# A change to a kernel

A Trainium2 kernel in raw Bass. Each change is traced through the code before it is run; then its result is given, and at the end why.

## The inputs

From the reference program:

~~~python
D_MODEL = 1024
BATCH = 1
SEQ = 256
DEPTH = 1
N_MEM = 256
NORM_EPS = 1e-6
NEG_INF = -1e30
MIX_WIDTH = D_MODEL
MOBA_WIDTH = MIX_WIDTH // 2
RET_WIDTH = MIX_WIDTH - MOBA_WIDTH
MOBA_HEAD_DIM = 64
MOBA_HEADS = MOBA_WIDTH // MOBA_HEAD_DIM
MOBA_BLOCK = 256
MOBA_TOPK = 3
MOBA_Q_BLOCK = 32
ROPE_THETA = 500000.0
ROPE_DIM = MOBA_HEAD_DIM // 4
RET_HEADS = 4
RET_V_DIM = RET_WIDTH // RET_HEADS
RET_QK_DIM = RET_V_DIM // 2
RET_CHUNK = 128
RET_THETA = 10000.0
CROSS_HEADS = 4
CROSS_HEAD_DIM = D_MODEL // CROSS_HEADS
D_FF = -(-8 * D_MODEL // (3 * 256)) * 256
W_MQ = MOBA_WIDTH
W_MK = MOBA_WIDTH
W_MV = MOBA_WIDTH
W_RQ = RET_HEADS * RET_QK_DIM
W_RK = RET_HEADS * RET_QK_DIM
W_RV = RET_WIDTH
W_RG = RET_WIDTH
IN_PROJ_WIDTH = W_MQ + W_MK + W_MV + W_RQ + W_RK + W_RV + W_RG
DEPTH_2 = 2
Q_BLOCK = 128
D_FF_2 = 4 * D_MODEL
N_EVEN = (DEPTH_2 + 1) // 2
N_ODD = DEPTH_2 // 2
A_HEADS = 8
A_HEAD_DIM = 64
A_WIDTH = A_HEADS * A_HEAD_DIM
A_ROT_DIM = A_HEAD_DIM // 4
def setup_inputs(seed=0):
    out = dict(first_inputs(seed))
    for name, value in second_inputs(seed + 1).items():
        if name != "x":
            out[name + "_2"] = value
    return out
def setup_inputs(seed=0):
    import zlib
    import numpy as np
    out = dict(_drawn_inputs(seed))
    spreads = {}
    factors = {'norm_mix_pre_2': 2.751,
     'norm_mix_post_2': 4.777,
     'norm_ffn_pre_2': 4.437,
     'norm_ffn_post_2': 4.962,
     'odd_q_norm_2': 8.0,
     'odd_kv_norm_2': 6.608}
    for name, (base, spread) in spreads.items():
        noise = np.random.default_rng([zlib.crc32(name.encode()), seed]).standard_normal(out[name].shape)
        drawn = base * np.exp(spread * noise) if base else spread * noise
        out[name] = __import__('jax').numpy.asarray(drawn.astype(out[name].dtype))
    for name, factor in factors.items():
        out[name] = (out[name] * factor).astype(out[name].dtype)
    return out
~~~

## The kernel

This version passes the check below. Parts that the changes do not touch are left out, as marked.

~~~python
from contextlib import ExitStack
import concourse.bass as bass
import numpy as np
from concourse import mybir
F32 = mybir.dt.float32
F32R = mybir.dt.float32r
I32 = mybir.dt.int32
ALU = mybir.AluOpType
ACT = mybir.ActivationFunctionType
AX = mybir.AxisListType.X
P = 128
SEQ, D = 256, 1024
TT = SEQ // P
KC = D // P
# ... lines 15 to 28 left out
TURNED = len(PRE)
# ... lines 30 to 65 left out
LATENTS = 4 + 4 * 5
# ... lines 67 to 73 left out
def block_kernel(nc, A, out):
    with ExitStack() as ctx:
        def sb(name, shape, dt=F32):
            return ctx.enter_context(nc.sbuf_tensor(name, shape, dt))
        def sem(name):
            return ctx.enter_context(nc.semaphore(name))
# ... lines 80 to 85 left out
        hT_hi, hT_lo = hT[:, :, 0, :], hT[:, :, 1, :]
# ... lines 87 to 105 left out
        PS = ctx.enter_context(nc.psum_tensor("PS", [P, 8, 512], F32))
# ... lines 107 to 109 left out
        flat = work[:].rearrange("p a b -> p (a b)")
# ... lines 111 to 119 left out
        def acc(t, width=None):
# ... lines 121 to 136 left out
        acc_copied = sem("acc_copied")
        tb_ready = sem("tb_ready")
        tb_high = sem("tb_high")
        tb_free = [sem(f"tb_free{i}") for i in range(4)]
# ... lines 141 to 149 left out
        class Steps:
            def __init__(self, eng, s):
                self.eng, self.s, self.n = eng, s, 0
            def mark(self, ins):
                self.n += 1
                ins.then_inc(self.s, 1)
            def wait(self):
                self.eng.wait_ge(self.s, self.n)
            def link(self, ins):
                self.mark(ins)
                self.wait()
        def out_banks(a, t):
            return PS[:, a.out_bank + t, :] if a.H * a.dv == 512 else acc(t).rearrange("p a b -> p (a b)")
        class Attention:
            def __init__(self, name, heads, dv, scale, causal_blocks, q, k, v):
                self.H, self.dv, self.scale, self.q, self.k, self.v = heads, dv, scale, q, k, v
                self.masked = causal_blocks
                self.out_bank, self.score_bank, self.prob_bank = 0, 4, 6
                self.cols = [(0, P), (P, 3 * P)] if causal_blocks else [(0, 2 * P), (2 * P, 4 * P)]
                self.mask = [causal[:, P:2 * P], causal[:]]
                width = self.cols[1][1]
                scored = 3 * width if causal_blocks else 0
                def slots(at, count):
                    return [flat[:, at + i * width:at + (i + 1) * width] for i in range(count)]
                self.paired = causal_blocks and heads == 8
                if self.paired:
                    self.E, self.ET = slots(0, 4), slots(4 * width, 4)
                else:
                    self.S, self.E, self.ET = slots(0, 3), slots(scored, 3), slots(scored + 3 * width, 2)
# ... lines 179 to 189 stand in the diff
            return lambda head, a, b: [tile[:, head, a:b]]
        zeros = gT_hi[:, 0:2, :].rearrange("p c m -> p (c m)")
        tok1 = region(0, TT, 3072)
        qT1, kT1 = region(6144, 4, SEQ), region(7168, 4, SEQ)
        rkT = tok1[:, 0, 0:1024].rearrange("p (h m) -> p h m", m=SEQ)
        rqT = tok1[:, 1, 0:512].rearrange("p (c m) -> p c m", m=SEQ)
        decay = region(9216, 4, 2 * P)
        sil = tok1[:, :, 2560:3072]
        mem = h[:]
        mix = tok1[:, :, 1536:2560]
        k_tok, q_tok, v_tok = h[:], region(2048, TT, D), region(4096, TT, D)
        kT2, qT2 = region(6144, KC, SEQ), region(8192, KC, SEQ)
        moba = Attention("moba", 8, 64, 64**-0.5, True, half_rows(qT1), half_rows(kT1),
# ... lines 203 to 219 left out
        dsa = Attention("dsa", 8, 64, 64**-0.5, True, half_rows(qT3), half_rows(kT3),
                        lambda head, s: vg_tok[:, s, 64 * head:64 * head + 64])
        dsa.out_bank = 2
        dsa.mask = [keep[:, 0:P], keep[:, P:3 * P]]
# ... lines 224 to 230 left out
        dsa.score_bank, dsa.prob_bank = 6, 4
        ret_scores, ret_decayed, ret_out = sem("ret_scores"), sem("ret_decayed"), sem("ret_out")
# ... lines 233 to 244 left out
        def index_head(b, j):
            t, heads = (0, 4) if b < 4 else (1, 2)
            return 2 * (heads * ((b - 4 * t) // 2) + j) + b % 2
        class Mlp:
            def __init__(self, name, chunks, cols, up_name, down_name, gated, rows, after):
                self.rows, self.after = rows, after
                self.summed = sem(name + "_summed")
# ... lines 252 to 257 left out
                self.part = sem(name + "_part")
                self.hid = sem(name + "_hid")
                self.turned = sem(name + "_turned")
                self.high = sem(name + "_high")
# ... lines 262 to 264 left out
            def rows_of(self, tile, c, t):
                at = self.blocks if c == self.n - 1 else 0
# ... lines 267 to 276 left out
        def pair_rows_of(m, tile, c, p):
            at = (m.blocks if c == m.n - 1 else 0) + 2 * p
# ... lines 279 to 281 left out
        ALL, LOW, HIGH = slice(0, P), slice(0, 64), slice(64, P)
# ... lines 283 to 286 left out
        def padded_heads(tile, first=0):
            count = tile.shape[1]
            blocks = slice(first, first + count // 2)
# ... lines 290 to 300 left out
        def by_head(cols):
            heads = cols.rearrange("p (h s d) -> p h s d", s=2, d=64)
# ... lines 303 to 310 left out
        def tb_done(eng, n):
            eng.wait_ge(tb_free[n % 4], n // 4 + 1)
# ... lines 313 to 482 left out
        def _(act):
# ... lines 484 to 511 left out
            def high_banks(count, dst, bank=None):
                for i in range(count):
                    act.wait_ge(tb_ready, n["tb"] + 1)
                    d, blocks = dst(i)
                    act.activation(d, PS[:, 4 + n["tb"] % 4 if bank is None else bank, 0:blocks * P].rearrange("p (b m) -> p b m", m=P),
                                   ACT.Copy).then_inc(tb_high, 1)
                    n["tb"] += 1
# ... lines 519 to 528 left out
            def plain_banks(count, dst, parity=0):
                for i in range(count):
                    if parity is None or i % 2 == parity:
                        act.wait_ge(tb_ready, n["tb"] + 1)
                        for place, rows, blocks in dst(i):
                            ins = act.activation(place, bank_part(n["tb"], rows, blocks), ACT.Copy)
# ... lines 535 to 542 left out
            def evict(t, dsts, stat):
                wait_acc(t)
                scale = by_rows(stat(t))
                for dst, src in dsts(t):
                    ins = act.activation(dst, src, ACT.Copy, scale=scale)
                ins.then_inc(acc_copied, 1)
# ... lines 549 to 585 left out
            def half_rows(tile, chunk):
                return lambda i: (tile[:, chunk:chunk + 4, token_cols(i)], 4)
# ... lines 588 to 632 left out
            def attention(a, heads=None, splits=True):
                for hd in heads or range(a.H):
# ... lines 635 to 638 left out
                    if hd >= 3:
                        act.wait_ge(a.turned, hd - 2)
                    for t in range(TT):
                        if a.masked:
                            act.wait_ge(a.maxed, TT * hd + t + 1)
                        c0, c1 = a.cols[t]
                        src = a.S[hd % 3][:, c0:c1] if a.masked else PS[:, a.score_bank + hd % 2, c0:c1]
                        ins = act.activation(a.E[hd % 3][:, c0:c1], src, ACT.Exp, bias=a.nb[:, hd, t:t + 1],
                                             scale=-1.0 if a.masked else a.scale, accum_out=a.sums[:, hd, t:t + 1])
                    ins.then_inc(a.probs, 1)
            def exponentials(a, pair):
                for hd in (2 * pair, 2 * pair + 1):
                    for t in range(TT):
                        act.wait_ge(a.maxed, TT * hd + t + 1)
                        place = a.E[hd % 4][:, slice(*a.cols[t])]
                        ins = act.activation(place, place, ACT.Exp, bias=a.nb[:, hd, t:t + 1], scale=-1.0, accum_out=a.sums[:, hd, t:t + 1])
                    ins.then_inc(a.probs, 1)
# ... lines 656 to 664 stand in the diff
                return whole(lambda t: tile[:, t, :].rearrange("p (a b) -> p a b", b=512))
            def mlp(m):
                def part(c, it=None, tiles=range(TT)):
                    for t in tiles:
                        if t == 0:
                            act.wait_ge(m.up_done, c + 1 if it is None else it + (c + 1))
                        else:
# ... lines 672 to 674 left out
                        act.activation(part_tile[:, t, 0:256], m.up_bank[t][:, 0:256], ACT.Silu, scale=scale).then_inc(m.part, 1)
                def high(c, it=None):
                    for t in range(TT):
                        k = 2 * c + t + 1
                        act.wait_ge(m.turned, k if it is None else it * 2 + k)
                        act.activation(m.rows_of(gT_hi, c, t),
                                       m.turn_bank[t][:, 0:m.cols].rearrange("p (b m) -> p b m", m=P), ACT.Copy).then_inc(m.high, 1)
# ... lines 682 to 704 left out
            def squared_mlp(m):
                def first_part(t):
# ... lines 707 to 710 left out
                    act.activation(part_tile[:, t, :], m.up_bank[t], ACT.Relu).then_inc(m.part, 1)
                def first_high():
                    for t in range(TT):
                        act.wait_ge(m.turned, t + 1)
                        act.activation(m.rows_of(gT_hi, 0, t), m.turn_bank[t].rearrange("p (b m) -> p b m", m=P), ACT.Copy).then_inc(m.high, 1)
                def high(c, it=None):
                    for p in range(2):
# ... lines 718 to 721 left out
                        act.activation(pair_rows_of(m, gT_hi, c, p), hidT[:, 2 * p:2 * p + 2, :], ACT.Copy).then_inc(m.high, 1)
                def part(c, it=None):
                    for p in range(2):
# ... lines 725 to 729 left out
                        act.activation(sumT[:, 2 * p:2 * p + 2, :], pair_half(p, 1), ACT.Copy).then_inc(m.part, 1)
# ... lines 731 to 763 left out
            at = 0
# ... lines 765 to 792 left out
            values = rows2(tok1[:, :, 2048:3072])
# ... lines 794 to 807 left out
            exponentials(moba, 0)
            split_to(n["used"] + 1)
            for pair in range(2):
                exponentials(moba, pair + 1)
                copy_odd(moba, pair)
            split_to(n["used"] + 2)
            evict(0, rows2(k_tok), mem_rows)
            exponentials(moba, 3)
# ... lines 816 to 823 stand in the diff
            plain_banks(2, tiles2(kT2))
            high_banks(2, half_rows(hT_hi, 4))
            plain_banks(2, lambda i: tiles2(kT2)(2 + i))
            act.wait_ge(ret_ss, TT)
            boundary(0, 4, False)
            group(4, rows2(q_tok), lambda t: rows_stat(0, t))
# ... lines 830 to 851 left out
            act.activation(idx_raw, PS[0:80, 4 + n["tb"] % 4, 0:SEQ], ACT.Copy).then_inc(tb_free[n["tb"] % 4], 1)
            n["tb"] += 1
            act.wait_ge(tb_ready, n["tb"] + 1)
            for t in range(TT):
                scale = by_rows(even_rows(t))
                raw = PS[:, 4 + n["tb"] % 4, P * t:P * t + 80]
                for i in range(2):
                    act.activation(ki_tok[:, t, 64 * i:64 * i + 64], raw[:, 0:64], ACT.Copy, scale=scale).then_inc(idx_copied, 1)
                act.activation(wi[:, t, :], raw[:, 64:80], ACT.Copy, scale=scale).then_inc(idx_copied, 1)
            act.sem_inc(tb_free[n["tb"] % 4], 1)
# ... lines 862 to 866 left out
            def index_relu(first, last):
                for b in range(first, last):
                    act.wait_ge(tb_ready, n["tb"] + 1)
                    act.activation(INDEX_HOME[b], PS[:, 4 + n["tb"] % 4, :], ACT.Relu).then_inc(tb_free[n["tb"] % 4], 1)
# ... lines 871 to 894 left out
            exponentials(dsa, 0)
            split_to(n["used"] + 1)
            for pair in range(2):
                exponentials(dsa, pair + 1)
                copy_odd(dsa, pair)
            evict(0, rows2(vg_tok), even_rows)
            exponentials(dsa, 3)
            evict(1, rows2(vg_tok), even_rows)
            copy_odd(dsa, 2)
            for t in range(TT):
# ... lines 905 to 912 stand in the diff
            split_to(n["used"] + 3)
            n["used"] += 4
            e = n["used"]
            n["copied"] += TT
            def square_latents(t):
                wait_acc(t)
# ... lines 919 to 921 left out
            def high_queries(t):
                high_banks(1, lambda i: (hT_hi[:, 0:3, token_cols(t)], 3))
            def high_keys(t):
                high_banks(1, lambda i: (hT_hi[:, 3:5, token_cols(t)], 2))
# ... lines 926 to 937 left out
            def copy_keys(g):
                act.wait_ge(keys_done, 2 * g + 1)
                for place, bank in key_places(g, 0):
                    ins = act.activation(place, bank, ACT.Copy)
                ins.then_inc(keys_copied, 1)
            def copy_values(g):
                act.wait_ge(values_done, g + 1)
                act.activation(v4[:, 0, 512 * g:512 * g + 512], PS[:, 2, :], ACT.Copy).then_inc(values_copied[0], 1)
# ... lines 946 to 953 left out
            act.dma_start(kT4[64:96, 1:16, :], kT4[64:96, 0:1, :].to_broadcast([32, 15, SEQ])).then_inc(rope_spread, 16)
# ... lines 955 to 984 left out
        def _(dve):
            steps = Steps(dve, dve_step)
            n = {"split": 0, "tb": 0, "high": 0, "copied": 0, "used": 0}
            def split(u, it=None, some=range(KC)):
# ... lines 989 to 992 left out
                for part, cols in enumerate(pieces(u)):
# ... lines 994 to 1000 left out
                    if col is None:
                        ins = dve.tensor_tensor(lo, raw, hi, ALU.subtract)
                    elif FIRST["ukv"] <= u < FIRST["odd_out"]:
                        for low, source, high in zip(by_part(lo), by_head(raw), by_part(hi)):
                            ins = dve.scalar_tensor_tensor(out=low, in0=source, scalar=gcol[:, col + TURNED * k:col + TURNED * k + 1],
                                                           in1=high, op0=ALU.mult, op1=ALU.subtract)
                    else:
                        ins = dve.scalar_tensor_tensor(out=lo, in0=raw, scalar=gcol[:, col + TURNED * k:col + TURNED * k + 1], in1=hi,
                                                       op0=ALU.mult, op1=ALU.subtract)
                if len(pieces(u)) - 1 in some:
                    ins.then_inc(w_low, 1)
# ... lines 1012 to 1019 left out
            def low_banks(count, dst, bank=None):
                for i in range(count):
                    n["high"] += 1
                    dve.wait_ge(tb_high, n["high"])
                    hi, lo, blocks = dst(i)
                    dve.tensor_tensor(lo, PS[:, 4 + n["tb"] % 4 if bank is None else bank, 0:blocks * P].rearrange("p (b m) -> p b m", m=P),
                                      hi.bitcast(F32), ALU.subtract).then_inc(tb_free[n["tb"] % 4], 1)
                    n["tb"] += 1
            def low_half(hi, lo, t, half, bank=None):
                part = (slice(0, P), slice(4 * half, 4 * half + 4), token_cols(t))
# ... lines 1030 to 1034 left out
            def plain_banks(count, dst, parity=1):
                for i in range(count):
                    if i % 2 == parity:
                        dve.wait_ge(tb_ready, n["tb"] + 1)
                        for place, rows, blocks in dst(i):
                            ins = dve.tensor_copy(place, bank_part(n["tb"], rows, blocks))
# ... lines 1041 to 1052 left out
            def rotate(rows, at, half, cos, sin, place=0):
                heads = rows.shape[2]
# ... lines 1055 to 1061 left out
                steps.wait()
# ... lines 1063 to 1088 left out
            def add_to_stream(b, t):
                stat = added(b, t)
                steps.wait()
                dve.wait_ge(rstd_ready, stat + 1)
                for i in range(2):
                    cols = slice(512 * i, 512 * i + 512)
                    dve.scalar_tensor_tensor(out=x[:, t, cols], in0=work[:, 2 * t + i, :], scalar=rstd[:, stat:stat + 1], in1=x[:, t, cols],
                                             op0=ALU.mult, op1=ALU.add).then_inc(x_ready, 1)
# ... lines 1097 to 1137 left out
            def attention(a, heads=None, splits=True, rows=None):
                def masked_max(hd):
                    dve.wait_ge(a.scores, hd + 1)
                    if hd >= 3:
                        dve.wait_ge(a.probs, hd - 2)
                    if a.masked:
                        for t in range(TT):
                            c0, c1 = a.cols[t]
# ... lines 1146 to 1148 left out
                    else:
                        steps.link(dve.tensor_reduce(a.mx[:, hd, :], PS[:, a.score_bank + hd % 2, :].rearrange("p (t s) -> p t s", t=TT),
                                                     AX, ALU.max))
                        dve.tensor_scalar(a.nb[:, hd, :], a.mx[:, hd, :], -a.scale, None, ALU.mult).then_inc(a.maxed, 1)
                def copy_turned(hd):
                    dve.wait_ge(a.turned, hd + 1)
                    if hd >= 2:
                        dve.wait_ge(a.summed, hd - 1)
                    dve.tensor_copy(a.ET[hd % 2], PS[:, a.prob_bank + hd % 2, 0:a.cols[1][1]]).then_inc(a.copied, 1)
# ... lines 1158 to 1166 left out
            def masked_maxima(a, pair):
                for hd in (2 * pair, 2 * pair + 1):
                    dve.wait_ge(a.scores, hd + 1)
                    if hd >= 4:
                        dve.wait_ge(a.turned, hd - 3)
                    for t in range(TT):
                        c0, c1 = a.cols[t]
# ... lines 1174 to 1184 stand in the diff
                if t == 0:
                    dve.wait_ge(a.summed, heads.stop)
                    steps.link(dve.reciprocal(a.sums[:, heads, :], a.sums[:, heads, :]))
                dve.tensor_tensor(dst[:, t, 512 * half:512 * half + 512].rearrange("p (h d) -> p h d", d=a.dv),
                                  PS[:, 2 * t + half, :].rearrange("p (h d) -> p h d", d=a.dv),
                                  a.sums[:, heads, t:t + 1].to_broadcast([P, a.H // 2, a.dv]), ALU.mult).then_inc(h_ready, 1)
            def out_rows(a, meanwhile=None, first=True):
                if first:
                    for t in range(TT):
                        low_half(hT_hi, hT_lo, t, 0)
                for t in range(TT):
                    normalise_half(a, h, t, 1)
                if meanwhile:
# ... lines 1198 to 1200 left out
            def normalise(a, dst):
                dve.wait_ge(a.summed, a.H)
                steps.link(dve.reciprocal(a.sums, a.sums))
                for t in range(TT):
                    dve.tensor_tensor(dst[:, t, 0:a.H * a.dv].rearrange("p (h d) -> p h d", d=a.dv),
                                      out_banks(a, t).rearrange("p (h d) -> p h d", d=a.dv),
                                      a.sums[:, :, t:t + 1].to_broadcast([P, a.H, a.dv]), ALU.mult).then_inc(h_ready, 1)
            def mlp(m):
                def act_part(c, it=None, tiles=range(TT)):
                    for t in tiles:
                        k = 2 * c + t + 1
                        dve.wait_ge(m.part, k if it is None else it * 2 + k)
                        dve.scalar_tensor_tensor(out=hidden[:, t, 0:256], in0=m.up_bank[t][:, 256:512],
                                                 scalar=rstd[:, m.stat(t):m.stat(t) + 1], in1=part_tile[:, t, 0:256],
                                                 op0=ALU.mult, op1=ALU.mult).then_inc(m.hid, 1)
                def low(c, it=None):
                    for t in range(TT):
                        k = 2 * c + t + 1
                        dve.wait_ge(m.high, k if it is None else it * 2 + k)
                        dve.tensor_tensor(m.rows_of(gT_lo, c, t),
                                          m.turn_bank[t][:, 0:m.cols].rearrange("p (b m) -> p b m", m=P),
                                          m.rows_of(gT_hi, c, t).bitcast(F32), ALU.subtract).then_inc(m.low, 1)
# ... lines 1223 to 1245 left out
            def squared_mlp(m):
                def first_part(t):
                    dve.wait_ge(m.part, t + 1)
                    dve.tensor_tensor(hidden[:, t, :], part_tile[:, t, :], part_tile[:, t, :], ALU.mult).then_inc(m.hid, 1)
                def first_low():
                    for t in range(TT):
                        dve.wait_ge(m.high, t + 1)
                        dve.tensor_tensor(m.rows_of(gT_lo, 0, t), m.turn_bank[t].rearrange("p (b m) -> p b m", m=P),
                                          m.rows_of(gT_hi, 0, t).bitcast(F32), ALU.subtract).then_inc(m.low, 1)
                def squares(c, it=None):
                    for p in range(2):
                        pair, done = slice(2 * p, 2 * p + 2), 2 * (c - 1) + p + 1
                        part = 2 * c + p + 1
                        dve.wait_ge(m.part, part if it is None else it * 2 + part)
                        dve.tensor_tensor(sumT[:, pair, :], pair_half(p, 0), sumT[:, pair, :], ALU.add).then_inc(m.summed, 1)
                        dve.wait_ge(m.summed, done if it is None else it * 2 + done)
                        dve.scalar_tensor_tensor(out=hidT[:, pair, :], in0=sumT[:, pair, :], scalar=0.0, in1=sumT[:, pair, :],
                                                 op0=ALU.max, op1=ALU.mult).then_inc(m.hid, 1)
                def low(c, it=None):
                    for p in range(2):
                        k = 2 * c + p + 1
                        dve.wait_ge(m.high, k if it is None else it * 2 + k)
                        dve.tensor_tensor(pair_rows_of(m, gT_lo, c, p), hidT[:, 2 * p:2 * p + 2, :],
                                          pair_rows_of(m, gT_hi, c, p).bitcast(F32), ALU.subtract).then_inc(m.low, 1)
# ... lines 1270 to 1296 left out
            def angles():
# ... lines 1298 to 1302 left out
                steps.wait()
                for s in range(2):
                    steps.mark(dve.tensor_scalar(k[:, :, s, :], a[:, :, s, :], 0.5 / np.pi, 0.25 * s, ALU.mult, ALU.add))
                steps.wait()
# ... lines 1307 to 1313 left out
            def half_rows(chunk):
                return lambda i: (hT_hi[:, chunk:chunk + 4, token_cols(i)], hT_lo[:, chunk:chunk + 4, token_cols(i)], 4)
# ... lines 1316 to 1337 left out
            split_to(n["used"])
            dve.wait_ge(padded, 1)
            plain_banks(2, turned_r)
            split_to(n["used"] + 3)
            n["used"] += 4
            n["copied"] += TT
# ... lines 1344 to 1359 stand in the diff
                    dve.wait_ge(ret_out, hd - 1)
# ... lines 1361 to 1368 stand in the diff
                dve.tensor_reduce(ssq[:, RETENTION + 4 * t:RETENTION + 4 * t + 4], work[:, 4 + t, :].rearrange("p (h d) -> p h d", d=128), AX, ALU.add)\
                    .then_inc(ret_ss, 1)
            dve.wait_ge(ret_rstd, 1)
            dve.wait_ge(gate_ready, 1)
            for t in range(TT):
                for hd in range(4):
                    cols, stat = slice(128 * hd, 128 * hd + 128), RETENTION + 4 * t + hd
                    ins = dve.scalar_tensor_tensor(out=mix[:, t, 512 + cols.start:512 + cols.stop], in0=PS[:, 2 + t, cols],
                                                   scalar=rstd[:, stat:stat + 1], in1=sil[:, t, cols], op0=ALU.mult, op1=ALU.mult)
                ins.then_inc(h_ready, 1)
            plain_banks(2, tiles2(kT2))
            low_banks(2, half_rows(4))
# ... lines 1381 to 1408 left out
            def index_sum(first, last):
                for b in range(first, last):
                    t = 0 if b < 4 else 1
                    c0, c1 = dsa.cols[t]
                    heads, width = (4, P) if t == 0 else (2, 2 * P)
# ... lines 1414 to 1423 left out
            def largest(t):
                m8 = dsa.mx.rearrange("p h t -> p (h t)")[:, 0:8]
                c0, c1 = dsa.cols[t]
# ... lines 1427 to 1454 left out
            steps.link(dve.tensor_scalar(keep, left, -2e38, MASKED, ALU.is_gt, ALU.mult))
            for tile, mask in zip(dsa.mask, moba.mask):
                steps.mark(dve.tensor_tensor(tile, tile, mask, ALU.add))
            dve.wait_ge(acc_copied, n["copied"])
            for t in range(TT):
                dve.tensor_tensor(cx_tok[:, t, 0:512], cx_tok[:, t, 0:512], cx_tok[:, t, 512:1024], ALU.mult).then_inc(h_ready, 1)
            split_to(n["used"] + 3)
            n["used"] += 4
            n["copied"] += TT
            plain_banks(2, paired(uT))
# ... lines 1465 to 1485 stand in the diff
            split_to(n["used"] + 3)
            n["used"] += 4
            e = n["used"]
            n["copied"] += TT
            def copy_queries(t):
                dve.wait_ge(ss_ready, LATENTS + 2 * t + 1)
                dve.tensor_copy(d_tok[:, t, 0:384], PS[:, 2 * t, 0:384]).then_inc(latent_ready, 1)
            def copy_latents(t):
                s, key = rows_stat(4, t), LATENTS + 2 * t
                dve.wait_ge(rstd_ready, key + 1)
                dve.tensor_scalar(d_tok[:, t, 384:640], PS[:, 2 * t + 1, 0:256], rstd[:, key:key + 1], None, ALU.mult)
                dve.tensor_scalar(d_tok[:, t, 640:672], PS[:, 2 * t + 1, 256:288], rstd[:, s:s + 1], None, ALU.mult)\
# ... lines 1498 to 1505 left out
            def copy_keys(g):
                dve.wait_ge(keys_done, 2 * g + 2)
                for place, bank in key_places(g, 1):
                    ins = dve.tensor_copy(place, bank)
                ins.then_inc(keys_copied, 1)
# ... lines 1511 to 1530 left out
            dve.wait_ge(tb_high, n["high"] + 1)
            dve.tensor_copy(kT4[64:96, 0, :], PS[64:96, 4 + n["tb"] % 4, 2 * P:4 * P]).then_inc(rope_copied, 1)
# ... lines 1533 to 1565 left out
        def _(pe):
            n = {"u": 0, "tb": 0, "h": 0, "copied": 0, "x": 0}
            def products(u, t, kc0, kcs, widths, bank, first, last, hi, lo, fresh=False, it=None, between=None, banks=None):
# ... lines 1569 to 1572 left out
                for i, (rows, w) in enumerate(((hi, w_hi), (lo, w_hi), (hi, w_lo))):
                    if fresh and i == 2:
                        split_ready(u, it)
                    for k in range(kcs):
# ... lines 1577 to 1579 left out
                        for j, width in enumerate(widths):
                            if banks is None or j in banks:
                                at = k * total + sum(widths[:j])
# ... lines 1583 to 1594 left out
            def project(units, kcs, widths, hi=hT_hi, lo=hT_lo, kc0=0, copies=0, banks=0, rows=None, hooks=None, chunks=None, order=None,
                        second=None, update=False):
                before, hooks, turned_rows = n["copied"], hooks or {}, set()
                for t, j in order or [(t, j) for t in range(TT) for j in range(units)]:
                    if (t, j) in hooks:
                        hooks[t, j]()
                    if j == 0 and before:
                        pe.wait_ge(acc_copied, before - 1 + t)
                    kc = kc0 + j * kcs
                    if chunks:
                        kc %= chunks
                    for half in range(kc // 4, (kc + kcs - 1) // 4 + 1):
                        if rows is not None and (t, half) not in turned_rows:
                            tb_done(pe, rows(t, half) if callable(rows) else rows + 2 * t + half)
                            turned_rows.add((t, half))
                    between = {place[2:]: run for place, run in hooks.items() if place[:2] == (t, j)}
                    place = (n["u"] + j, t, kc, kcs, widths, lambda t, i: PS[:, banks + 2 * t + i, :], j == 0, j == units - 1, hi, lo)
                    if second and (t, j) == (0, 0):
                        products(*place, fresh=True, banks=[0])
                        second()
                        mm = products(*place, banks=[1])
                    elif update and (t, j) == (1, units - 1):
                        products(*place, between=between, banks=[0]).then_inc(acc_bank, 1)
                        mm = products(*place, banks=[1])
                    else:
                        mm = products(*place, fresh=t == 0, between=between)
                    if t == 1:
                        mm.then_inc(w_used, 1)
                    elif j == units - 1:
                        mm.then_inc(acc_half, 1)
                n["u"] += units
                n["copied"] += copies
# ... lines 1627 to 1643 left out
            def turn(sources, rows=P, bank=None):
# ... lines 1645 to 1648 left out
                mm.then_inc(tb_ready, 1)
                n["tb"] += 1
            def turned(count):
                for i in range(count):
                    tb_done(pe, n["tb"] - count + i)
# ... lines 1654 to 1667 left out
            def attention(a, heads=None, rows=None, free=None):
                def scores(hd):
                    if hd >= 2:
                        if a.masked:
                            pe.wait_ge(a.maxed, TT * (hd - 1))
                        else:
                            pe.wait_ge(a.probs, hd - 1)
                    for t in range(TT):
                        c0, c1 = a.cols[t]
                        pairs = list(zip(a.q(hd, t * P, (t + 1) * P), a.k(hd, 0, c1 - c0)))
                        for i, (q, k) in enumerate(pairs):
                            mm = pe.matmul(PS[:, a.score_bank + hd % 2, c0:c1], q, k, start=i == 0, stop=i == len(pairs) - 1)
                    mm.then_inc(a.scores, 1)
                def turn_probs(hd):
                    pe.wait_ge(a.probs, hd + 1)
# ... lines 1683 to 1686 left out
                    mm.then_inc(a.turned, 1)
                def values(hd):
                    pe.wait_ge(a.copied, hd + 1)
                    for t in range(TT):
                        c0, c1 = a.cols[t]
                        blocks = (c1 - c0) // P
                        for s in range(blocks):
                            mm = pe.matmul(out_banks(a, t)[:, hd * a.dv:(hd + 1) * a.dv], a.ET[hd % 2][:, c0 + s * P:c0 + (s + 1) * P],
                                           a.v(hd, s), start=s == 0, stop=s == blocks - 1)
                    mm.then_inc(a.summed, 1)
                for hd in heads or range(a.H + 3):
# ... lines 1698 to 1703 left out
                    if hd >= 3:
                        values(hd - 3)
                    if rows is not None and hd == a.H + 1:
                        turn_half(rows, 0)
            def paired_scores(a, pair):
                if pair >= 1:
                    pe.wait_ge(a.maxed, TT * 2 * pair)
                for t in range(TT):
                    c0, c1 = a.cols[t]
                    for hd in (2 * pair, 2 * pair + 1):
                        (q,), (k,) = a.q(hd, t * P, (t + 1) * P), a.k(hd, 0, c1 - c0)
                        mm = pe.matmul(PS[:, a.score_bank + hd % 2, c0:c1], q, k, start=True, stop=True)
                mm.then_inc(a.scores, 2)
# ... lines 1717 to 1724 stand in the diff
                        mm = pe.transpose(PS[:, a.prob_bank + hd % 2, b * P:(b + 1) * P], a.E[hd % 4][:, b * P:(b + 1) * P], ident[:])
                    mm.then_inc(a.turned, 1)
# ... lines 1727 to 1738 stand in the diff
                    wait_h()
                    turn([tile[:, t, at + P * b:at + P * (b + 1)] for b in range(4)])
            def out_project(tile, **more):
# ... lines 1742 to 1755 stand in the diff
                        for i, b in enumerate(blocks):
# ... lines 1757 to 1769 stand in the diff
                def up_bank(t, _):
                    return m.up_bank[t]
                def down_bank(t, i):
                    return PS[:, 2 * t + i, :]
                def up(c, it=None, first=False):
                    if not first:
# ... lines 1776 to 1794 left out
                def turn_hidden(c, it=None):
                    for t in range(TT):
# ... lines 1797 to 1800 left out
                        mm.then_inc(m.turned, 1)
# ... lines 1802 to 1822 left out
                def part(c, j, t, between=None):
# ... lines 1824 to 1849 left out
            def squared_mlp(m, behind=None, between=None):
                assert m.rows == n["tb"] - 2
                def up_block(u, j, b):
                    s = u % RING
                    for i in range(4):
                        k, at = 4 * j + i, 512 * i + P * b
# ... lines 1856 to 1901 left out
                def up(c, it=None):
                    u = m.u0 + 4 * c - 2
                    for j in range(2):
                        high_ready(u + j, it)
                        split_ready(u + j, it)
                        for b in range(4):
                            if j == 0 and b % 2 == 0:
                                summed = 2 * (c - 2) + b // 2 + 1
                                pe.wait_ge(m.summed, summed if it is None else it * 2 + summed)
# ... lines 1911 to 1932 left out
                def part(c, j, t, between=None):
# ... lines 1934 to 1967 left out
            def tile0():
# ... lines 1969 to 1976 left out
            wide = [512, 512]
# ... lines 1978 to 1996 left out
            def turns_and_scores(a, pair, later):
                paired_turns(a, pair)
                paired_scores(a, later)
            def moba_scores():
                turned(6)
                paired_scores(moba, 0)
            by_unit = [(t, j) for j in range(4) for t in range(TT)]
            project(4, 2, wide, gT_hi, gT_lo, copies=2, rows=n["tb"] - 6, order=by_unit,
                    hooks={(1, 1): moba_scores, (0, 2): lambda: paired_scores(moba, 1), (1, 2): lambda: turns_and_scores(moba, 0, 2),
                           (0, 3): lambda: paired_turns(moba, 1), (1, 3): lambda: paired_scores(moba, 3)})
            paired_turns(moba, 2)
            pe.wait_ge(acc_copied, n["copied"] - 1)
            paired_values(moba, 0)
# ... lines 2010 to 2018 stand in the diff
                turn_half(mix, 512)
                turn_rows(k_tok, False, [1])
                tb_done(pe, n["tb"] - 4)
            mixed = n["tb"] + 3
            project(4, 2, wide, update=True, hooks={(0, 2): rest_of_rows, (1, 0): lambda: tb_done(pe, mixed), (1, 2): tile0})
            project(4, 2, wide, copies=2, rows=n["tb"] - 2, hooks={(0, 3): tile1})
# ... lines 2025 to 2027 left out
            def cross_scores():
                turned(4)
                attention(cross, [0])
            project(4, 2, wide, gT_hi, gT_lo, copies=2, order=by_unit,
                    hooks={(0, 1): query_rows, (0, 3): cross_scores, (1, 3): lambda: attention(cross, [1])})
# ... lines 2033 to 2052 left out
            def turn_back():
# ... lines 2054 to 2057 left out
                mm.then_inc(tb_ready, 2)
# ... lines 2059 to 2063 left out
            def index_products(first, last):
                for b in range(first, last, 2):
                    t = 0 if b < 4 else 1
                    heads, width = (4, P) if t == 0 else (2, 2 * P)
# ... lines 2068 to 2074 left out
                    mm.then_inc(tb_ready, 2)
# ... lines 2076 to 2095 left out
            turn_gate(0)
            paired_turns(dsa, 2)
            copied()
            turn_gate(1)
            paired_values(dsa, 0)
            paired_values(dsa, 1)
            paired_turns(dsa, 3)
# ... lines 2103 to 2109 stand in the diff
            def turn_queries(t):
                pe.wait_ge(latent_ready, 1 + t)
                turn([d_tok[:, t, P * b:P * (b + 1)] for b in range(3)])
            def turn_latents(t):
                pe.wait_ge(acc_copied, n["down"] + 1 + t)
                latent = [d_tok[:, t, P * b:P * (b + 1)] for b in range(3, 5)]
                if t == 0:
# ... lines 2117 to 2136 left out
            def keys(g):
                u = n["u"]
                high_ready(u)
                for bank in range(2):
                    for p in range(2):
                        pair = 2 * bank + p
# ... lines 2143 to 2294 left out
~~~

## The check

Each version is built for the chip and then run in the instruction-level simulator with its race detector on. The run must end, and the outputs must be finite and agree with the reference within bounds. A version can fail by a data race, a semaphore race, a deadlock, NaN or inf, wrong values, a read of memory that it has not written, or a refusal by the build. The simulator fills memory that was never written with NaN and refuses most reads of bytes that still belong to an earlier tile.

## Change 1, to the kernel above

~~~diff
--- before.py
+++ after.py
@@ -179,11 +179,20 @@
                 self.scores = sem(name + "_scores")
                 self.maxed = sem(name + "_maxed")
                 self.probs = sem(name + "_probs")
+                self.normed = sem(name + "_normed")
                 self.turned = sem(name + "_turned")
                 self.copied = sem(name + "_copied")
                 self.odd_copied = sem(name + "_odd_copied")
                 self.summed = sem(name + "_summed")
                 self.mx, self.nb, self.sums = (tile[:, 0:heads, :] for tile in row_stats)
+        def result_bank(a, b):
+            return PS[:, a.out_bank + b, :].rearrange("p (c m) -> p c m", m=SEQ)
+        def result_rows(tile, b):
+            return tile[:, 2 * b:2 * b + 2, :]
+        def pair_of_heads(a, pair):
+            width = a.cols[1][1]
+            at = 2 * width * (pair % 2)
+            return flat[:, at:at + 2 * width].rearrange("p (h c) -> p h c", c=width)
         def half_rows(tile):
             return lambda head, a, b: [tile[64 * (head % 2):64 * (head % 2) + 64, head // 2, a:b]]
         def head_rows(tile):
@@ -656,9 +665,15 @@
             def copy_odd(a, pair):
                 hd = 2 * pair + 1
                 act.wait_ge(a.turned, hd + 1)
-                if hd >= 4:
-                    act.wait_ge(a.summed, hd - 3)
+                if pair == 2:
+                    act.wait_ge(a.summed, 1)
+                elif pair == 3:
+                    act.wait_ge(tb_ready, n["tb"] + 1)
                 act.activation(a.ET[hd % 4], PS[:, a.prob_bank + hd % 2, 0:a.cols[1][1]], ACT.Copy).then_inc(a.odd_copied, 1)
+            def high_result(a, b):
+                act.wait_ge(tb_ready, n["tb"] + 1)
+                act.activation(result_rows(hT_hi, b), result_bank(a, b), ACT.Copy).then_inc(tb_high, 1)
+                n["tb"] += 1
             def whole(tile, width=512):
                 return lambda t: [(tile(t), acc(t) if width == 512 else acc(t, width))]
             def rows2(tile):
@@ -816,8 +831,9 @@
             evict(1, rows2(k_tok), mem_rows)
             copy_odd(moba, 2)
             copy_odd(moba, 3)
+            high_result(moba, 0)
             split_to(n["used"] + 3)
-            high_banks(2, half_rows(hT_hi, 0))
+            high_result(moba, 1)
             for t in range(TT):
                 act.wait_ge(ret_out, 4)
                 act.activation(work[:, 4 + t, :], PS[:, 2 + t, :], ACT.Square).then_inc(ret_sq, 1)
@@ -905,8 +921,9 @@
                 act.wait_ge(conv_ready, t + 1)
                 act.activation(hT_hi[:, 4:8, token_cols(t)], y_conv[:, :, token_cols(t)], ACT.Copy).then_inc(conv_high, 1)
             copy_odd(dsa, 3)
+            high_result(dsa, 0)
             split_to(n["used"] + 2)
-            high_banks(2, lambda i: (hT_hi[:, 0:4, i * P:(i + 1) * P], 4))
+            high_result(dsa, 1)
             boundary(3, 4, ahead=1, squares=False)
             squared_mlp(mlps[0])
             boundary_after(4, mlps[0])
@@ -1174,11 +1191,27 @@
                         dve.tensor_tensor_reduce(
                             out=a.E[hd % 4][:, c0:c1], in0=PS[:, a.score_bank + hd % 2, c0:c1], in1=a.mask[t], scale=-a.scale,
                             scalar=-PICKED, op0=ALU.add, op1=ALU.min, accum_out=a.nb[:, hd, t:t + 1]).then_inc(a.maxed, 1)
+            def divide(a, pair):
+                heads, probs = slice(2 * pair, 2 * pair + 2), pair_of_heads(a, pair)
+                dve.wait_ge(a.probs, heads.stop)
+                steps.link(dve.reciprocal(a.sums[:, heads, :], a.sums[:, heads, :]))
+                for t in range(TT):
+                    part = probs[:, :, slice(*a.cols[t])]
+                    ins = dve.tensor_tensor(part, part, a.sums[:, heads, t:t + 1].to_broadcast([P, 2, a.cols[t][1] - a.cols[t][0]]), ALU.mult)
+                ins.then_inc(a.normed, 1)
+            def low_result(a, b):
+                n["high"] += 1
+                dve.wait_ge(tb_high, n["high"])
+                dve.tensor_tensor(result_rows(hT_lo, b), result_bank(a, b), result_rows(hT_hi, b).bitcast(F32),
+                                  ALU.subtract).then_inc(tb_free[n["tb"] % 4], 1)
+                n["tb"] += 1
             def copy_even(a, pair):
                 hd = 2 * pair
                 dve.wait_ge(a.turned, hd + 1)
-                if hd >= 4:
-                    dve.wait_ge(a.summed, hd - 3)
+                if pair == 2:
+                    dve.wait_ge(a.summed, 1)
+                elif pair == 3:
+                    dve.wait_ge(tb_ready, n["tb"] + 1)
                 dve.tensor_copy(a.ET[hd % 4], PS[:, a.prob_bank + hd % 2, 0:a.cols[1][1]]).then_inc(a.copied, 1)
             def normalise_half(a, dst, t, half):
                 heads = slice(half * a.H // 2, (half + 1) * a.H // 2)
@@ -1344,16 +1377,19 @@
             masked_maxima(moba, 0)
             split_to(n["used"])
             masked_maxima(moba, 1)
+            divide(moba, 0)
             split_to(n["used"] + 1)
             copy_even(moba, 0)
             masked_maxima(moba, 2)
+            divide(moba, 1)
             copy_even(moba, 1)
+            divide(moba, 2)
             split_to(n["used"] + 2)
             masked_maxima(moba, 3)
             copy_even(moba, 2)
+            divide(moba, 3)
             copy_even(moba, 3)
             dve.wait_ge(decay_loaded, 16)
-            normalise(moba, mix)
             for hd in range(4):
                 dve.wait_ge(ret_scores, hd + 1)
                 if hd >= 2:
@@ -1361,8 +1397,8 @@
                 for c0, c1 in ((0, 2 * P), (2 * P, 3 * P)):
                     ins = dve.tensor_tensor(work[:, hd % 2, c0:c1], PS[:, 4 + hd % 2, c0:c1], decay[:, hd, 0:c1 - c0], ALU.mult)
                 ins.then_inc(ret_decayed, 1)
-                if hd == 1:
-                    low_banks(2, half_rows(0))
+                if hd < TT:
+                    low_result(moba, hd)
             split_to(n["used"] + 3)
             for t in range(TT):
                 dve.wait_ge(ret_sq, t + 1)
@@ -1465,21 +1501,25 @@
             split_to(n["used"])
             masked_maxima(dsa, 0)
             masked_maxima(dsa, 1)
+            divide(dsa, 0)
             copy_even(dsa, 0)
             split_to(n["used"] + 1)
             masked_maxima(dsa, 2)
+            divide(dsa, 1)
             copy_even(dsa, 1)
+            divide(dsa, 2)
             masked_maxima(dsa, 3)
             copy_even(dsa, 2)
+            divide(dsa, 3)
             for t in range(TT):
                 dve.wait_ge(gate_turned, t + 1)
                 dve.wait_ge(convolved, 1)
                 dve.tensor_tensor(y_conv[:, :, token_cols(t)], PS[:, t, :].rearrange("p (b m) -> p b m", m=P), y_conv[:, :, token_cols(t)],
                                   ALU.mult).then_inc(conv_ready, 1)
             copy_even(dsa, 3)
-            normalise(dsa, h)
+            low_result(dsa, 0)
             split_to(n["used"] + 2)
-            low_banks(2, lambda i: (hT_hi[:, 0:4, i * P:(i + 1) * P], hT_lo[:, 0:4, i * P:(i + 1) * P], 4))
+            low_result(dsa, 1)
             boundary(3, 4, ahead=1)
             squared_mlp(mlps[0])
             boundary_after(4, mlps[0])
@@ -1717,8 +1757,8 @@
             def copied_turn(a, hd):
                 pe.wait_ge(a.odd_copied if hd % 2 else a.copied, hd // 2 + 1)
             def paired_turns(a, pair):
+                pe.wait_ge(a.normed, pair + 1)
                 for hd in (2 * pair, 2 * pair + 1):
-                    pe.wait_ge(a.probs, hd + 1)
                     if hd >= 2:
                         copied_turn(a, hd - 2)
                     for b in range(3):
@@ -1727,12 +1767,17 @@
             def paired_values(a, pair):
                 for hd in (2 * pair, 2 * pair + 1):
                     copied_turn(a, hd)
-                    for t in range(TT):
-                        c0, c1 = a.cols[t]
-                        blocks = (c1 - c0) // P
-                        for s in range(blocks):
-                            mm = pe.matmul(out_banks(a, t)[:, hd * a.dv:(hd + 1) * a.dv], a.ET[hd % 4][:, c0 + s * P:c0 + (s + 1) * P],
-                                           a.v(hd, s), start=s == 0, stop=s == blocks - 1)
+                if pair % 2:
+                    tb_done(pe, n["tb"] - 4)
+                for s in range(2):
+                    for i, half in enumerate((LOW, HIGH)):
+                        hd = 2 * pair + i
+                        mm = pe.matmul(result_bank(a, pair // 2)[half, pair % 2, P * s:SEQ], a.v(hd, s), a.ET[hd % 4][:, 2 * P * s:SEQ + P * s],
+                                       start=s == 0, stop=s == 1)
+                if pair % 2:
+                    mm.then_inc(tb_ready, 1)
+                    n["tb"] += 1
+                else:
                     mm.then_inc(a.summed, 1)
             def turn_half(tile, at):
                 for t in range(TT):
@@ -1742,14 +1787,14 @@
                 at = n["tb"] - 2
                 project(4, 2, wide, update=True, rows=lambda t, half: at + 2 * half + t, second=lambda: pe.wait_ge(h_ready, n["h"] + 1),
                         hooks={(0, 1): lambda: turn_half(tile, 512), (1, 2): tile0}, **more)
-            def retention(meanwhile):
-                def scores(hd):
-                    if hd >= 2:
-                        pe.wait_ge(ret_decayed, hd - 1)
-                    for s, (c0, c1) in enumerate(((0, 2 * P), (2 * P, 3 * P))):
-                        mm = pe.matmul(PS[:, 4 + hd % 2, c0:c1], rkT[:, hd, s * P:(s + 1) * P], rqT[:, hd // 2, s * P:SEQ],
-                                       start=True, stop=True)
-                    mm.then_inc(ret_scores, 1)
+            def retention_scores(hd):
+                if hd >= 2:
+                    pe.wait_ge(ret_decayed, hd - 1)
+                for s, (c0, c1) in enumerate(((0, 2 * P), (2 * P, 3 * P))):
+                    mm = pe.matmul(PS[:, 4 + hd % 2, c0:c1], rkT[:, hd, s * P:(s + 1) * P], rqT[:, hd // 2, s * P:SEQ],
+                                   start=True, stop=True)
+                mm.then_inc(ret_scores, 1)
+            def retention():
                 def values(hd):
                     pe.wait_ge(ret_decayed, hd + 1)
                     for t, blocks in enumerate(((0,), (1, 2))):
@@ -1757,13 +1802,10 @@
                             mm = pe.matmul(PS[:, 2 + t, hd * P:(hd + 1) * P], work[:, hd % 2, b * P:(b + 1) * P],
                                            tok1[:, i, 2048 + P * hd:2048 + P * (hd + 1)], start=i == 0, stop=i == len(blocks) - 1)
                     mm.then_inc(ret_out, 1)
-                for hd in range(5):
-                    if hd < 4:
-                        scores(hd)
-                    if hd == 1:
-                        meanwhile()
-                    if hd >= 1:
-                        values(hd - 1)
+                for hd in range(4):
+                    if hd >= 1 and hd < 3:
+                        retention_scores(hd + 1)
+                    values(hd)
             def mlp(m, behind=None, between=None):
                 assert m.rows == n["tb"] - 2
                 kcu = m.blocks // 2
@@ -2010,9 +2052,11 @@
             paired_values(moba, 1)
             paired_turns(moba, 3)
             paired_values(moba, 2)
+            for hd in range(2):
+                retention_scores(hd)
             paired_values(moba, 3)
             copied()
-            retention(lambda: turn_half(mix, 0))
+            retention()
             turned(2)
             def rest_of_rows():
                 turn_rows(k_tok, False, [0])
@@ -2103,7 +2147,7 @@
             paired_values(dsa, 2)
             paired_values(dsa, 3)
             pe.wait_ge(conv_low, TT)
-            project(4, 2, wide, update=True, kc0=4, chunks=KC, hooks={(1, 0): lambda: turn_half(h, 0), (0, 2): lambda: turned(2), (1, 3): tile0},
+            project(4, 2, wide, update=True, kc0=4, chunks=KC, hooks={(0, 2): lambda: turned(2), (1, 3): tile0},
                     order=[(0, 0), (0, 1), (1, 0), (0, 2), (0, 3), (1, 1), (1, 2), (1, 3)])
             squared_mlp(mlps[0], tile0)
             rows = n["tb"] - 2
~~~

### Trace

1. Hunks in order.
 - Attention gains semaphore `normed`, and `result_bank`, `result_rows` and `pair_of_heads` are new: views of PSUM bank `out_bank + b`, of hT blocks and of `flat`.
 - ACT `copy_odd`: pair 2 waits `summed` 1 and pair 3 waits `tb_ready`. `high_result` is new (result bank into hT_hi, increments `tb_high`).
 - ACT moba and dsa: `high_banks` replaced by two `high_result` calls, one on each side of a `split_to`.
 - DVE: `divide` and `low_result` are new, and `copy_even` waits like `copy_odd`.
 - DVE moba and dsa: `divide` calls inserted, `normalise` dropped, `low_banks` replaced by `low_result`.
 - PE: `paired_turns` waits `normed`. `paired_values` writes transposed results, and odd pairs raise `tb_ready`.
 - PE: retention is split, with scores 0 and 1 issued before `paired_values(moba, 3)`.
 - PE dsa out-projection: hook `(1, 0): lambda: turn_half(h, 0)` removed.

2. Is the transposed product right? E columns 0:128 hold query block 0, and 128:384 hold query block 1 against key blocks 0 and 1. After turning, ET columns 0:256 are key block 0 for both query blocks, and 256:384 are key block 1 for query block 1. The new loop uses `a.ET[hd % 4][:, 2 * P * s:SEQ + P * s]`: 0:256 for s=0, 256:384 for s=1, into result columns 0:256 and 128:256. The shapes agree, and each output is 64 partitions by at most 256 columns. Heads 2·pair and 2·pair+1 land in LOW and HIGH, slot `pair % 2`, bank `pair // 2`, so block `pair` of hT holds rows 128·pair onward, as the old turn gave.

3. Can one `start` destroy another group? The PSUM page of the Trainium skill says a first matmul clears written bits over the bank in the quadrants it writes. LOW owns quadrants 0 and 1, HIGH owns 2 and 3, so they are independent. Pair 1's start clears pair 0's bits only after pair 0 has finished. Data is kept, so the sums survive.

4. Does `divide` normalise correct bytes? `pair_of_heads` starts at 768·(pair%2) with two slots of 384, which are E[0], E[1] or E[2], E[3]. It waits `a.probs` up to `heads.stop`, by which time both exponentials have completed on ACT's FIFO. The reciprocal is linked before use. PE turns only after `a.normed` reaches pair+1. Scaling each query row before turning equals scaling the output.

5. Could moba's new waits form a cycle? `divide(moba, 0)` needs probs 2, from `exponentials(moba, 0)`, which needs maxed values only. PE's turns of pair 0 at (1,2) need normed 1. `divide(1)` needs probs 4, fed by maxima 1. Turns of pair 1 at (0,3) need normed 2 and copied 1, while scores 2 were issued at (1,2). `divide(2)` needs scores 2 only. `divide(3)` needs probs 8, from scores 3 at (1,3). No printed wait points backwards.

6. ET reuse. Pair 2 overwrites ET[0] and ET[1], read by pair 0's values, and waits `summed` 1, raised by pair 0. Pair 3 overwrites ET[2] and ET[3], and waits `tb_ready` at n+1, which pair 1's last matmul raises. No turn lies between the turned heads and that point, so the three counters agree.

7. Early retention scores write banks 4 and 5, which `masked_maxima(moba, 3)` reads. PE has already passed `pe.wait_ge(a.normed, pair + 1)` for pair 3, and `divide(3)` follows those maxima on DVE. Decayed scores go to flat 0:384 and 512:896, over E[0] to E[2]. `copy_even(moba, 3)` has seen turned 7, so head 6 was turned from E[2] already. This holds.

8. Moba result banks are 0 and 1. Entry is guarded by `pe.wait_ge(acc_copied, n["copied"] - 1)`. Exit: retention writes banks 2 and 3 after `copied()`, and `turned(2)` then waits for the two `tb_free` increments that `low_result` makes, before `project` writes bank 0. The moba exit is ordered.

9. h_ready balance: two `normalise` increments and two `turn_half` waits go per block, so the counts remain matched. The removed waits must still be examined for what else they ordered.

10. Dsa exit. The code sets `dsa.out_bank = 2`, so results lie in banks 2 and 3. The readers are `high_result(dsa, 0)` and `low_result(dsa, 0)` on bank 2, then, after `split_to(n["used"] + 2)`, `high_result(dsa, 1)` and `low_result(dsa, 1)` on bank 3. After `paired_values(dsa, 3)` PE waits `conv_low` and runs `project` in order (0,0), (0,1), (1,0), (0,2). Outputs go to `PS[:, banks + 2 * t + i, :]`: t=0 uses banks 0 and 1, while (1,0) uses banks 2 and 3 with start at j == 0.

11. What holds (1,0) back until the result banks are read? Before, hook (1,0) ran `turn_half(h, 0)`, whose `wait_h` followed `normalise(dsa, h)`, the reader of banks 2 and 3. That hook is gone. `turned(2)` sits at (0,2), after (1,0). For t=1, j=0 the code has `pe.wait_ge(acc_copied, before - 1 + t)`, but those copies are the vg evictions, issued on ACT before `copy_odd(dsa, 3)` and so before the result reads. `rows` is not passed, so no `tb_done` is issued. `fresh=t == 0` is False for (1,0).

12. Might weight waits order it by accident? Unit 1's split is waited for at (0,1). Even if that split lay in `split_to(n["used"] + 2)`, it would cover only bank 2's readers, because `high_result(dsa, 1)` and `low_result(dsa, 1)` come after the split on both queues. `split_to`'s body is left out. Should its ACT or DVE wait depend on `w_used` from (1,0), bank 3 would be overwritten before it is read, giving wrong values as well. `conv_low` counts the convolution half; its increments are unprinted, but the conv work precedes `copy_odd(dsa, 3)` on ACT (`conv_high`) and `copy_even(dsa, 3)` on DVE (`conv_ready`).

13. Consequence: the PE write of banks 2 and 3 at (1,0) and the ACT and DVE reads of the attention result have no ordering edge. The PSUM page warns that a TensorE write against a ScalarE or VectorE read in one bank and quadrant is a collision, and the overwrite would also destroy the result.

14. Weighing: the moba half closes on `turned(2)`, and the arithmetic, counters and ET reuse hold. The dsa half lost the wait that protected banks 2 and 3. The forecast is that the race detector reports the out-projection's (1,0) matmuls against `high_result` or `low_result` for dsa. Wrong values rank second, should a split wait happen to order the overwrite first.

Verdict before the run: it fails with a data race (chance of passing: 6 in 100).

### Result

The version failed with a data race.

~~~text
PsumBankConflict: PSUM bank conflict (core 0): PE WRITE(PS) and the earlier Activation READ(PS) both use PSUM bank 2, partitions 0-31, and nothing orders them: the earlier instruction is Activation instruction #427 and engine PE is only synchronized with Activation instructions through #426.
Prior Instruction I-1281 : ACT Activation wait:S[tb_ready]>=68 out=[dt.float32r@hT_set:[[4096, 128], [512, 2], [1, 256]]] in=[dt.float32@PS_set+1024:[[4096, 128], [1, 512]], 0, 1, 0] func=ActivationFunctionType.Copy  update:S[tb_high]++1
Current Instruction I-5858 :  PE Matmult wait:S[acc_copied]>=20 out=[dt.float32@PS_set+1024:[[4096, 128], [1, 512]]] in=[dt.float32r@w_hi_set+4096:[[8192, 128], [1, 512]], dt.float32r@hT_set+2176:[[4096, 128], [1, 128]]] start_tensor_calc=True stop_tensor_calc=False tile_size=(128, 128) tile_position=(0, 0) 
~~~

## Trying a fix

Step 11 found this: PE I-5858 at (1,0), waiting only `acc_copied` 20, overwrites bank 2, read by ACT I-1281 (#427) `high_result(dsa, 0)`. The repair needs `turned(2)` at (1,0); reading both results before `split_to`, which likely awaits `w_used`, avoids a cycle.

~~~diff
--- before.py
+++ after.py
@@ -923,6 +923,6 @@
             copy_odd(dsa, 3)
             high_result(dsa, 0)
+            high_result(dsa, 1)
             split_to(n["used"] + 2)
-            high_result(dsa, 1)
             boundary(3, 4, ahead=1, squares=False)
             squared_mlp(mlps[0])
@@ -1519,6 +1519,6 @@
             copy_even(dsa, 3)
             low_result(dsa, 0)
+            low_result(dsa, 1)
             split_to(n["used"] + 2)
-            low_result(dsa, 1)
             boundary(3, 4, ahead=1)
             squared_mlp(mlps[0])
@@ -2148,5 +2148,5 @@
             paired_values(dsa, 3)
             pe.wait_ge(conv_low, TT)
-            project(4, 2, wide, update=True, kc0=4, chunks=KC, hooks={(0, 2): lambda: turned(2), (1, 3): tile0},
+            project(4, 2, wide, update=True, kc0=4, chunks=KC, hooks={(1, 0): lambda: turned(2), (1, 3): tile0},
                     order=[(0, 0), (0, 1), (1, 0), (0, 2), (0, 3), (1, 1), (1, 2), (1, 3)])
             squared_mlp(mlps[0], tile0)
~~~

Both `tb_free` increments come from `low_result`, which follows `high_result` through `tb_high`, so banks 2 and 3 are read before (1,0) writes. The results depend only on `paired_values`, already issued, so no cycle appears. Counts stay the same, and (1,0) still precedes the use of blocks 0 to 3, which begins at (0,2). The remaining risk is a later fault hidden by this race, or an order constraint in the left-out `split_to`. Chance of passing: 86 in 100.

The patched version passed the check.

The run confirms that the patch cures the reported race; the patched version was not run on a chip. Only the hook move supplies the missing edge. The two swaps add order on the guess that the left-out `split_to` "likely awaits `w_used`", were not shown to be needed, and give up splitting ahead of bank 3's reads.

## Why change 1 failed

The PSUM page of the Trainium skill gives the rule: accesses by two engines to one bank and quadrant must be ordered. Before the change, the removed `turn_half(h, 0)` most likely gave that order, its `wait_h` following `normalise(dsa, h)`. A chip can be harmed, as nothing fixes the timing: by that page a TensorE write colliding with a ScalarE read raises an error and mostly returns wrong data, and a matmul that runs first overwrites the result.

The trace in hindsight. Steps 10 and 11 decided it, and both hold. Step 12's doubt about a split wait is settled for bank 2, since nothing orders that pair; bank 3 was not run separately. Step 9's count is right, and what the removed waits also ordered is taken up in steps 10 and 11. Steps 11 and 12 leaned on the unprinted `wait_h` and `split_to`. Step 5's "`divide(2)` needs scores 2 only" is too strong: on DVE it stands behind `copy_even(moba, 1)`, which waits for `turned` 3, the turn of head 2 at (0,3). That wait closes no cycle, since `divide(moba, 1)` comes before it, so the step's conclusion stands, as the pass of the patched version bears out.

To carry over. When a change removes a hook or wait because its data path is gone, list what else that wait ordered, and check that some order remains for each of those pairs; here it must hold before the first matmul that writes banks 2 and 3 in the loop's stated order.
